# A change to a kernel

A Trainium2 kernel in raw Bass. Each change is traced through the code before it is run; then its result is given, and at the end why.

## The inputs

From the reference program:

~~~python
D_MODEL = 2048
BATCH = 1
SEQ = 256
DEPTH = 2
N_A = DEPTH // 2
N_B = DEPTH - N_A
SSM_WIDTH = D_MODEL
SSM_GROUP = 16
SSM_GROUPS = SSM_WIDTH // SSM_GROUP
SSM_STATE = 64
N_HEADS = 16
N_KV = 4
HPG = N_HEADS // N_KV
HEAD_DIM = D_MODEL // N_HEADS
ATT_WIDTH = N_HEADS * HEAD_DIM
N_BRANCH = 3
CMP_LEN = 32
CMP_STRIDE = 16
SEL_LEN = 64
SEL_TOPK = 16
WINDOW = 512
WIN_QBLOCK = 128
SEL_QCHUNK = 32
SEL_BONUS = 1e3
NEG = -1e30
EPS = 1e-6
DEPTH_2 = 1
GDN_HEADS = 8
GDN_HEAD_DIM = 128
GDN_WIDTH = GDN_HEADS * GDN_HEAD_DIM
GDN_CONV = 4
GDN_CHUNK = 64
MOBA_HEADS = 8
MOBA_HEAD_DIM = 128
MOBA_WIDTH = MOBA_HEADS * MOBA_HEAD_DIM
MOBA_BLOCK = 256
MOBA_TOPK = 3
MOBA_Q_CHUNK = 16
REL_BUCKETS = 32
REL_MAX_DIST = 2048
D_FF = ((8 * D_MODEL // 3 + 255) // 256) * 256
PROJ_SPLITS = (GDN_WIDTH,) * 4 + (GDN_HEADS,) * 2 + (MOBA_WIDTH,) * 3 + (D_MODEL,) * 2
D_PROJ = sum(PROJ_SPLITS)
RMS_EPS = 1e-6
NEG_INF = -1e30
_drawn_inputs = setup_inputs
def setup_inputs(seed=0):
    out = dict(first_inputs(seed))
    for name, value in second_inputs(seed + 1).items():
        if name != "x":
            out[name + "_2"] = value
    return out
def setup_inputs(seed=0):
    import zlib
    import numpy as np
    out = dict(_drawn_inputs(seed))
    spreads = {}
    factors = {'norm_g': 8.0,
     'mod_b': 8.0,
     'ssm_lam_re': 8.0,
     'ssm_b_glu': 8.0,
     'kv_norm_g': 8.0,
     'kv_mod_b': 8.0,
     'cmp_pe': 8.0,
     'cmp_b1': 8.0,
     'cmp_b2': 26.499,
     'q_norm_w_2': 6.084,
     'k_norm_w_2': 5.703}
    for name, (base, spread) in spreads.items():
        noise = np.random.default_rng([zlib.crc32(name.encode()), seed]).standard_normal(out[name].shape)
        drawn = base * np.exp(spread * noise) if base else spread * noise
        out[name] = __import__('jax').numpy.asarray(drawn.astype(out[name].dtype))
    for name, factor in factors.items():
        out[name] = (out[name] * factor).astype(out[name].dtype)
    return out
~~~

## The kernel

This version passes the check below. Parts that the changes do not touch are left out, as marked.

~~~python
import math
from contextlib import ExitStack
import numpy as np
import concourse.bass as bass
import concourse.mybir as mybir
F32 = mybir.dt.float32
ALU = mybir.AluOpType
ACT = mybir.ActivationFunctionType
AX_X = mybir.AxisListType.X
ds = bass.ds
P = 128
T = 256
# ... lines 13 to 20 left out
STILES = G * N // P
SBLOCKS = STILES // 4
# ... lines 23 to 37 left out
COLS = [("final_g", 16), ("mix_g", 16), ("ffn_g", 16), ("conv_w", 96), ("q_norm", 1), ("k_norm", 1), ("o_norm", 1),
        ("c", 16), ("norm_g", 32), ("mod_b", 128), ("kv_norm_g", 16), ("ssm_d", 16), ("b_glu", 16),
# ... lines 40 to 56 left out
MIXED = ("u", "z", "glu", "out", "kv", "q")
# ... lines 58 to 60 left out
ROWS = ("mod0", "z")
# ... lines 62 to 76 left out
TURNS = {n: 4 * k for k, n in enumerate(m for m in MIXED if m not in ROWS)}
def build(nc, t):
    ctx = ExitStack()
    with ctx:
# ... lines 81 to 102 left out
        mod = sb("mod", [P, 128])
# ... lines 104 to 112 left out
        def col(name, lo=0, n=None):
            o, m = COL[name]
            return cols[:, o + lo:o + lo + (m - lo if n is None else n)]
# ... lines 116 to 119 left out
        def A(k, lo=0, n=512):
            return aux[:, 512 * k + lo:512 * k + lo + n]
# ... lines 122 to 125 left out
        SH0, SC0, GT0, KSH, KSC, SH1, SC1, GT1 = (mod[:, 16 * k:16 * k + 16] for k in range(8))
# ... lines 127 to 161 left out
        def stream_mod0(sp):
            for m in range(2):
                n, tile = mod0_slot(m)
                load(sp, n, 0, whole("mod", tile))
            for step in range(STEPS):
                for m in (2 * step + 2, 2 * step + 3):
                    if m < MOD0:
                        n, tile = mod0_slot(m)
                        load(sp, n, 0, whole("mod", tile))
# ... lines 171 to 174 left out
        def sp_u_rest(sp):
# ... lines 176 to 183 left out
            def pair_load(p):
                for x, (n, r) in enumerate(mod_slots("u", p // 2, p % 2)):
                    load(sp, n, r, whole("mod", 2 * PAIRS["u"] + 2 * p + x))
# ... lines 187 to 191 left out
                dense_load(p)
                pair_load(p)
        def stream_mixed(sp, name, src, mod_src):
            with sp.Fori(0, COUNT[name] // 8) as i:
                def rows(p):
                    for x, (n, r) in enumerate(mod_slots(name, i, p)):
                        load(sp, n, r, mod_src(i, 2 * PAIRS[name] + 2 * p + x))
                for p in range(2):
                    for k in (2 * p, 2 * p + 1):
                        n, r = place(name, i, k)
                        load(sp, n, r, src(i, k))
                        if k % 2 == 0:
                            rows(p)
        def tiles_of(name, count=SLOT):
            view = t["t_" + name]
            def src(i, k):
                from_ = view[k:k + 1] if isinstance(i, int) and i == 0 else view[ds(4 * i + k, 1)]
                return (lambda slot: slot[:, 0:count]), from_.rearrange("o p n -> (o p) n")
            return src
        def steps(eng, name, body, count=None):
            count = DENSE[name] if count is None else count
            if count // 4 > 1:
                with eng.Fori(0, count // 4) as i:
                    for k in range(4):
                        body(i, k)
            else:
                for k in range(count - count % 4):
                    body(0, k)
            for k in range(count - count % 4, count):
                body(0, k)
        def place(name, i, k):
            return (BASE[name] + 4 * (k // 2) + 3 * (k % 2), 2 * i) if name in MIXED else (BASE[name] + k, i)
        def mod_slots(name, i, k):
            if name == "u":
                return [(BASE[name] + 2 * k + x, i) for x in range(2)]
            return [(BASE[name] + 4 * k + (2 - x if name == "q" else 1 + x), 2 * i) for x in range(2)]
        def slot_ready(pe, name, i, k):
            n, r = place(name, i, k)
            wait_landed(pe, n, r)
            wait_free(pe, n, r)
            return n % RING
        def dense(pe, name, act, kd=KD, ready=None):
            def body(i, k):
                s = slot_ready(pe, name, i, k)
                w = ring[:, s, :].rearrange("p (j n) -> p j n", n=SLOT_COLS)
                for f in range(2):
                    for j in range(kd):
                        if ready and k == 0 and f == 0 and j % ready[2] == 0:
                            pe.wait_ge(ready[0], ready[1] + j // ready[2] + 1)
                        last = nc.tensor.matmul(bank[s][:, T * f:T * f + T], w[:, j, P * f:P * f + P], act[:, j, :],
                                                start=j == 0, stop=j == kd - 1)
                last.then_inc(products, 1)
            if name not in TURNS:
                steps(pe, name, body)
                return
            pairs = DENSE[name] // 2
            for m in range(DENSE[name]):
                body(m // 4, m % 4)
                if m % 2 == 0 and m:
                    mod_columns(pe, name, (m // 2 - 1) // 2, (m // 2 - 1) % 2)
            mod_columns(pe, name, (pairs - 1) // 2, (pairs - 1) % 2)
        def pe_u_tile(step, o):
            w = ring[:, slice_slot(step) % RING, 0:SLOT // 2].rearrange("p (j n) -> p j n", j=2)
            for j in range(2):
                last = nc.tensor.matmul(bank[o // 2][:, T * (o % 2):T * (o % 2) + T], w[:, j, P * o:P * o + P],
                                        hT[:, 2 * step + j, :], start=step == 0 and j == 0 and o % 2 == 0,
                                        stop=step == STEPS - 1 and j == 1 and o % 2 == 1)
            if step == STEPS - 1 and o % 2:
                last.then_inc(products, 1)
            elif o == 7:
                last.then_inc(slot_free[slice_slot(step) % RING], 1)
        def pe_u_rest(pe):
            for m in range(4):
                pe.wait_ge(u_in[m % 2], 16 * (m // 2 + 1))
                pe.wait_ge(u_drained, m + 1)
                w = U_ROOMS[m % 2].rearrange("p (j n) -> p j n", n=SLOT_COLS)
                for f in range(2):
                    for j in range(KD):
                        last = nc.tensor.matmul(bank[m][:, T * f:T * f + T], w[:, j, P * f:P * f + P], hT[:, j, :],
                                                start=j == 0, stop=j == KD - 1)
# ... lines 272 to 278 stand in the diff
                if m == 3:
                    act.nop().then_inc(slot_free[(BASE["u"] - 1) % RING], 1)
                act.wait_ge(params_in, 16 * N_PARAMS)
                nc.scalar.activation(u_all[:, 2 * m:2 * m + 2, :], bank[m % 4][:].rearrange("p (f n) -> p f n", f=2),
                                     ACT.Copy).then_inc(u_drained, 1)
        def dense_slot(pe, name, i, k, act, ready=None):
            s = slot_ready(pe, name, i, k)
            w = ring[:, s, :].rearrange("p (j n) -> p j n", n=SLOT_COLS)
            for f in range(2):
                for j in range(KD):
                    if ready and f == 0 and j % QUARTER == 0:
                        pe.wait_ge(ready[0], ready[1] + j // QUARTER + 1)
                    last = nc.tensor.matmul(bank[s][:, T * f:T * f + T], w[:, j, P * f:P * f + P], act[:, j, :],
                                            start=j == 0, stop=j == KD - 1)
            last.then_inc(products, 1)
        def dense_piece(s, act, first, count):
            w = ring[:, s, :].rearrange("p (j n) -> p j n", n=SLOT_COLS)
            for m in range(first, first + count):
                f, j = m // KD, m % KD
                last = nc.tensor.matmul(bank[s][:, T * f:T * f + T], w[:, j, P * f:P * f + P], act[:, j, :],
                                        start=j == 0, stop=j == KD - 1)
            if first + count == 2 * KD:
                last.then_inc(products, 1)
        def dense_rows(pe, name, act):
            def body(i, k):
                s = slot_ready(pe, name, i, k)
                w = ring[:, s, :].rearrange("p (j n) -> p j n", n=SLOT_COLS)
                for f in range(TT):
                    for j in range(KD):
                        last = nc.tensor.matmul(bank[s][:, T * f:T * f + T], act[:, j, P * f:P * f + P], w[:, j, :],
                                                start=j == 0, stop=j == KD - 1)
                last.then_inc(products, 1)
            steps(pe, name, body)
# ... lines 312 to 317 stand in the diff
            for n, r in slots:
                wait_landed(dve, n, r)
            s0, s1 = (n % RING for n, _ in slots)
            for j in range(KD):
                at = slice(SLOT_COLS * j, SLOT_COLS * j + SLOT_COLS)
                w, a = ring[:, s0:s1 + 1:s1 - s0, at], acc[:, k % 2]
                if j == 0:
                    nc.vector.tensor_scalar(a, w, c_act[:, j:j + 1], None, ALU.mult)
                else:
                    nc.vector.scalar_tensor_tensor(a, w, c_act[:, j:j + 1], a, ALU.mult, ALU.add)
                if j < KD - 1:
                    dve.drain()
            dve.drain().then_inc(acc_ready, 1)
            for s in (s0, s1):
# ... lines 332 to 338 stand in the diff
                for f in range(2):
                    last = nc.tensor.matmul(column(x, f), ACC[name][:, k % 2, x, P * f:P * f + P], ones[:, 0:1],
                                            start=True, stop=True)
            last.then_inc(acc_used, 1)
        def dve_mods(dve, name):
            with dve.Fori(0, 2) as i:
                for k in range(2):
                    mod_pair(dve, name, i, k)
            dve_mod_bias(dve, name)
# ... lines 348 to 354 stand in the diff
            for a in range(KD // 4):
                for q in range(4):
                    j = 4 * a + q
                    last = nc.tensor.matmul(out[32 * q:32 * q + 32, :], c_act[:, j:j + 1].to_broadcast([P, 32]), w[:, j, :],
                                            start=a == 0, stop=a == KD // 4 - 1)
            last.then_inc(rows_ready_m, 1)
        def mod_row_columns(stage, dst):
            for f in range(2):
                last = nc.tensor.matmul(dst[:, f:f + 1], stage[:, P * f:P * f + P], sel[:], start=True, stop=True)
            last.then_inc(cols_ready, 1)
        def product_ready(act, name, i, k):
            act.wait_ge(products, 4 * i + PBASE[name] + k + 1)
            act.wait_ge(params_in, 16 * N_PARAMS)
            n, r = place(name, i, k)
            return n % RING
        def loop_wait(act, sem, value):
            act.wait_ge(sem, value)
            act.wait_ge(params_in, 16 * N_PARAMS)
        def drain_to(act, name, dst, func=ACT.Copy, scale=1.0):
            def body(i, k):
                s = product_ready(act, name, i, k)
                at = slice(2 * k, 2 * k + 2) if isinstance(i, int) else ds(8 * i + 2 * k, 2)
                nc.scalar.activation(dst[:, at, :], bank[s][:].rearrange("p (f n) -> p f n", f=2), func,
                                     scale=scale).then_inc(slot_free[s], 1)
            steps(act, name, body)
        def wait_drained(eng, name):
            n = BASE[name] + COUNT[name] - 1
            eng.wait_ge(slot_free[n % RING], n // RING + 2)
        SQUARES = {"out": (1, B(1), None), "o": (9, B(0), B(3)), "out2": (17, B(1), None)}
        def act_mean_square(act, sq):
            act.wait_ge(x_ready, 1)
            nc.scalar.activation(sq, xT[:].rearrange("p j n -> p (j n)"), ACT.Square).then_inc(sq_ready, 1)
            act_root(act, 0)
        def act_root(act, k):
            act.wait_ge(ms_ready, k + 1)
            nc.scalar.activation(rstd[:], A(0, 0, T), ACT.Sqrt, scale=1.0 / D, bias=eps[:]).then_inc(std_ready, 1)
        def pe_mean_square(pe, sq):
            pe.wait_ge(sq_ready, 1)
            for j in range(KD):
                last = nc.tensor.matmul(A(0, 0, T), ones[:], sq[:, T * j:T * j + T], start=j == 0, stop=j == KD - 1)
            last.then_inc(ms_ready, 1)
        sq_sum = [W[:, 1024:1536], W[:, 1536:2048]]
        def pool_squares(pool, name):
            first, *rooms = SQUARES[name]
            rooms = [room for room in rooms if room is not None]
            pool.wait_ge(ms_ready, SUMS[name])
            pool.wait_ge(sq_ready, first + 1)
            for n in range(len(rooms)):
                nc.gpsimd.memset(sq_sum[n], 0.0)
            pool.drain()
            def body(i, k):
                pool.wait_ge(sq_ready, 4 * i + first + k + 1)
                for n, room in enumerate(rooms):
                    x = sq_sum[n].rearrange("p (f n) -> p f n", f=2)
                    nc.gpsimd.tensor_tensor(x, x, tiles(room)[:, ds(8 * i + 2 * k, 2), :], ALU.add)
                pool.drain().then_inc(sum_ready, 1)
            steps(pool, name, body, 8)
        SUMS = {"out": 1, "o": 2, "out2": 3}
        sum_ready = sem("sum_ready")
        def pe_residual(pe, name, act, ready):
            dense(pe, name, act, ready=ready)
            pe.wait_ge(sum_ready, 8 * SUMS[name])
            for n in range(1 if SQUARES[name][2] is None else 2):
                for f in range(2):
                    last = nc.tensor.matmul(A(n, 0, T), ones[:], sq_sum[n][:, T * f:T * f + T], start=f == 0, stop=f == 1)
            last.then_inc(ms_ready, 1)
        def act_residual(act, name, dst, k):
            first, sq, sq_gain = SQUARES[name]
            o = COL["final_g"][0]
            def body(i, k):
                s = product_ready(act, name, i, k)
                at = ds(8 * i + 2 * k, 2)
                to, from_ = dst[:, at, :], bank[s][:].rearrange("p (f n) -> p f n", f=2)
                if name == "out":
                    to = to.rearrange("p f (c s) -> p f s c", s=2)
                    from_ = bank[s][:].rearrange("p (f s c) -> p f s c", f=2, s=2)
                nc.scalar.activation(to, from_, ACT.Copy).then_inc(slot_free[s], 1)
                loop_wait(act, x_ready, 4 * i + first + k + 1)
                last = nc.scalar.activation(tiles(sq)[:, at, :], xT[:, at, :], ACT.Square)
                if sq_gain is not None:
# ... lines 435 to 564 left out
        def dve_residual(dve, name, out, gate):
            def body(i, k):
                if name in TURNS and k % 2 == 0:
# ... lines 568 to 581 left out
            if name in TURNS:
# ... lines 583 to 799 left out
        def act_start(act):
            for k in range(RING):
                act.nop().then_inc(slot_free[k], 1)
            act.wait_ge(cols_in, 48)
            nc.scalar.activation(c_act[:], col("c"), ACT.Silu).then_inc(c_ready, 1)
# ... lines 805 to 814 left out
        def pe_mod0(pe):
            pe.nop().then_inc(acc_used, 2)
# ... lines 817 to 852 left out
            pe.wait_ge(bT_kept, SBLOCKS)
# ... lines 854 to 862 left out
        def dve_norm0(dve, step):
# ... lines 864 to 866 left out
            nc.vector.tensor_tensor(SH0[:, at], A(1, first, 2), col("mod_b", first, 2), ALU.add)
            nc.vector.tensor_tensor(SC0[:, at], A(1, 16 + first, 2), col("mod_b", 16 + first, 2), ALU.add)
            dve.drain()
            nc.vector.scalar_tensor_tensor(gain[:, at], SC0[:, at], 1.0, col("norm_g", first, 2), ALU.add, ALU.mult)
# ... lines 871 to 907 left out
        bu_used = sem("bu_used")
# ... lines 909 to 926 left out
        def dve_ssm_params(dve):
            lr, li = col("lam_re"), col("lam_im")
# ... lines 929 to 983 left out
        def dve_ssm_matrices(dve):
# ... lines 985 to 1006 left out
            v.nop().then_inc(bb_ready, 1)
            scaled(CA_RE, CA_IM, C_RE, C_IM, t3, t2, lambda: dve_norm0(dve, 2))
        def pe_transposed(pe, b):
# ... lines 1010 to 1021 left out
            if b == SBLOCKS - 1:
# ... lines 1023 to 1027 left out
            dve.wait_ge(k0_ready, 1)
            nc.vector.tensor_copy(K0, A(2))
            dve.drain()
            nc.vector.tensor_tensor(K0, K0, A(3), ALU.subtract)
            dve.drain()
        def planes(x):
            return x.rearrange("p (k r n) -> p k r n", k=4, r=2)
        def both(x):
            return x.rearrange("p (k o n) -> p k o n", k=4, o=1).to_broadcast([P, 4, 2, P])
        def act_trig(act, b):
            act.wait_ge(frac_ready, b + 1)
            if b > 1:
                act.wait_ge(turned, b - 1)
                act.wait_ge(z_sined, b - 1)
            nc.scalar.activation(NSIN[b % 2], PH, ACT.Sin, scale=-TURN)
            nc.scalar.activation(COS[b % 2], PH, ACT.Sin, scale=TURN / 2)
            act.drain()
            nc.scalar.activation(COS[b % 2], COS[b % 2], ACT.Square)
            act.drain()
            nc.scalar.activation(COS[b % 2], COS[b % 2], ACT.Copy, scale=-2.0, bias=1.0).then_inc(trig_ready, 1)
        def z_place(b):
            m = b // 2
            i, k = m // 4, m % 4
            n, r = place("z", i, k)
            return i, k, n, m, *row_place(m)
        z_rows = bank[1][:]
        def row_place(m):
            return BASE["z"] + 4 * (m % 4 // 2) + 1 + m % 2, 2 * (m // 4)
        def act_ssm(act):
            def finish(b):
                act.wait_ge(ysum_ready, b + 1)
                nc.scalar.activation(u_all[:, b, :], u_all[:, b, :], ACT.Gelu_apprx_tanh).then_inc(y_kept, 1)
            for b in range(SBLOCKS):
                if b + 1 < SBLOCKS:
                    act_trig(act, b + 1)
                if b:
                    finish(b - 1)
                if b % 2:
                    i, k, n, m, row, turn = z_place(b)
                    s = product_ready(act, "z", i, k)
                    nc.scalar.copy(z_all[:, 2 * m:2 * m + 2, :],
                                   bank[s][:].rearrange("p (f n) -> p f n", f=2)).then_inc(slot_free[s], 1)
                    act.wait_ge(rows_ready_m, MOD0 + m + 1)
                    act.wait_ge(cols_ready, MOD0 + m)
                    nc.scalar.copy(rstd[:], z_rows[:, 0:SLOT_COLS]).then_inc(slot_free[row % RING], 1)
            finish(SBLOCKS - 1)
            act.drain()
            nc.scalar.activation(B(1), B(1), ACT.Silu).then_inc(z_kept, 1)
        def pe_ssm(pe):
            def inputs(b):
                pe.wait_ge(bu_used, b + 1)
                for r in range(2):
                    for s in range(2):
                        for k in range(4):
                            rows = slice(32 * k, 32 * k + 32)
                            at = P * (2 * s + r)
                            last = nc.tensor.matmul(A(k, P * r, P), BT[rows, b, at:at + P], u_all[rows, b, P * s:P * s + P],
                                                    start=s == 0, stop=s == 1)
                last.then_inc(bu_ready, 1)
            def outputs(b):
                pe.wait_ge(turned, b + 1)
                pe.wait_ge(z_sined, b + 1)
                if b:
                    pe.wait_ge(ysum_ready, b)
                y = bank[2][:, 0:T]
                zc, zs = planes(ZC), planes(ZS)
                for k in range(4):
                    rows = slice(32 * k, 32 * k + 32)
                    nc.tensor.matmul(y[rows, 0:P], K0[rows, 32 * b:32 * b + 32], u_all[rows, b, 0:P], start=True, stop=False)
                for m, (c, z, r) in enumerate(((CA_RE, zc, 0), (CA_RE, zs, 1), (CA_IM, zs, 0), (CA_IM, zc, 1))):
                    for k in range(4):
                        rows, at = slice(32 * k, 32 * k + 32), 32 * (4 * b + k)
                        nc.tensor.matmul(y[rows, 1:P], c[:, at:at + 32], z[:, k, r, 0:P - 1], start=False, stop=m == 3)
                for m, (c, z, r) in enumerate(((C_RE, zc, 0), (C_RE, zs, 1), (C_IM, zs, 0), (C_IM, zc, 1))):
                    for k in range(4):
                        rows, at = slice(32 * k, 32 * k + 32), 32 * (4 * b + k)
                        last = nc.tensor.matmul(y[rows, P:2 * P], c[:, at:at + 32], z[:, k, r, :], start=m == 0, stop=m == 3)
                last.then_inc(y_ready, 1)
            pe.wait_ge(u_drained, 8)
            inputs(0)
# ... lines 1108 to 1114 stand in the diff
                    slot_ready(pe, "z", i, k)
                dense_piece(n % RING, hT, KD * (b % 2), KD)
                if b % 2 == 0:
                    if m:
                        old, old_turn = row_place(m - 1)
                        wait_free(pe, old + RING, old_turn)
                        mod_row_columns(rstd[:], z_rows[:, 256 + 2 * m - 2:256 + 2 * m])
# ... lines 1122 to 1127 stand in the diff
        def dve_turns(dve, b):
            dve.wait_ge(turns_ready, b + 1)
            nc.vector.tensor_scalar(ROUNDED, PH, ROUND, ROUND, ALU.add, ALU.subtract).then_inc(rounded, 1)
        def dve_ssm(dve):
            v = nc.vector
            def finish(b):
# ... lines 1134 to 1140 stand in the diff
                w = aux[:].rearrange("p (k x n) -> p k x n", k=4, x=4)[:, :, 0:2, :]
                co, si = COS[b % 2], NSIN[b % 2]
                dve.wait_ge(trig_ready, b + 1)
                dve.wait_ge(bu_ready, b + 1)
                dve.wait_ge(frac_ready, min(b + 2, SBLOCKS))
                v.tensor_tensor(ms, w, both(si), ALU.mult)
                if b > 1:
                    dve.wait_ge(z_sined, b - 1)
                v.tensor_tensor(z, w, both(co), ALU.mult).then_inc(bu_used, 1)
                dve.drain()
                v.tensor_tensor(z[:, :, 0, :], z[:, :, 0, :], ms[:, :, 1, :], ALU.subtract)
                v.tensor_tensor(z[:, :, 1, :], z[:, :, 1, :], ms[:, :, 0, :], ALU.add)
                dve.drain()
                for k in range(4):
                    m = mag2[:, 4 * b + k:4 * b + k + 1].to_broadcast([P, P])
                    for r in range(2):
                        v.tensor_tensor_scan(z[:, k, r, :], m, z[:, k, r, :], 0.0, ALU.mult, ALU.add)
                if b + 2 < SBLOCKS:
                    dve_turns(dve, b + 2)
                dve.drain()
                if b:
                    finish(b - 1)
                co3 = co.rearrange("p (k n) -> p k n", k=4)
                v.tensor_tensor(zc[:, :, 0, :], z[:, :, 0, :], co3, ALU.mult)
                v.scalar_tensor_tensor(zc[:, :, 1, :], z[:, :, 1, :], -1.0, co3, ALU.mult, ALU.mult)
                dve.drain().then_inc(turned, 1)
            finish(SBLOCKS - 1)
        def dve_z_bias(dve):
            dve.wait_ge(cols_ready, MOD0 + 8)
            at = 4 * PAIRS["z"]
            nc.vector.tensor_tensor(mod[:, at:at + 16], z_rows[:, 256:272], col("mod_b", at, 16), ALU.add)
            dve.drain()
        def pool_ssm(pool):
            g = nc.gpsimd
            def turns_of(b):
                if b:
                    pool.wait_ge(trig_ready, b)
                f = turns[:, 4 * b:4 * b + 4].rearrange("p (a o) -> p a o", o=1).to_broadcast([P, 4, P])
                even = cst("iota").rearrange("p (o c s) -> p o s c", o=1, s=2)[:, :, 0, :].to_broadcast([P, 4, P])
                g.tensor_tensor(PH.rearrange("p (k n) -> p k n", k=4), f, even, ALU.mult)
                pool.drain().then_inc(turns_ready, 1)
                pool.wait_ge(rounded, b + 1)
                g.tensor_tensor(PH, PH, ROUNDED, ALU.subtract).then_inc(frac_ready, 1)
            pool.wait_ge(angle_ready, 1)
            pool.wait_ge(x_in, 32)
            pool.wait_ge(h_ready, 4)
            for b in range(2):
                turns_of(b)
            for b in range(SBLOCKS):
                if b + 2 < SBLOCKS:
                    turns_of(b + 2)
                pool.wait_ge(turned, b + 1)
                if b:
                    pool.wait_ge(y_ready, b)
                g.tensor_tensor(planes(ZS), planes(Z[b % 2]), both(NSIN[b % 2]), ALU.mult)
                pool.drain().then_inc(z_sined, 1)
        def act_glu(act):
            s_all = tiles(B(2))
            def body(i, k):
                s = product_ready(act, "glu", i, k)
                for f in range(2):
                    at = 2 * k + f
                    o = COL["b_glu"][0] + at
                    last = nc.scalar.activation(s_all[:, ds(8 * i + at, 1), :].rearrange("p a n -> p (a n)"),
                                                bank[s][:, T * f:T * f + T], ACT.Sigmoid,
                                                bias=cols[:, ds(8 * i + o, 1)])
                last.then_inc(slot_free[s], 1)
            steps(act, "glu", body)
        def dve_glu(dve):
            for s in range(DENSE["glu"]):
                if s % 2 == 0:
                    mod_pair(dve, "glu", s // 4, s // 2 % 2)
                if s == 0:
                    dve_z_bias(dve)
                    dve.wait_ge(yz_ready, 1)
                n, r = place("glu", s // 4, s % 4)
                dve.wait_ge(slot_free[n % RING], r + n // RING + 2)
                nc.vector.tensor_tensor(B(2, 512 * s, 512), B(2, 512 * s, 512), B(1, 512 * s, 512),
                                        ALU.mult).then_inc(glu_ready, 1)
            dve_mod_bias(dve, "glu")
        def pool_glu(pool):
            pool.wait_ge(y_kept, SBLOCKS)
# ... lines 1223 to 1260 left out
        def dve_norm1(dve):
            dve_rstd(dve, 1)
            dve_modulated(dve, tiles(B(0)), col("kv_norm_g"), KSC, KSH)
            dve_mods(dve, "kv")
            dve_modulated(dve, hT[:], col("norm_g", 16, 16), SC1, SH1)
# ... lines 1266 to 1272 left out
        def dve_cmp_in(dve):
            wait_drained(dve, "kv")
            for k, src in ((0, KC), (1, VC)):
                for h in range(2):
                    pe_ = col("pe", 32 * k + 16 * h, 16)
# ... lines 1278 to 1296 left out
        def act_cmp(act):
            for k in range(2):
                s = product_ready(act, "cmp", 0, k)
                nc.scalar.activation(hid[:, k, :], bank[s][:, 0:60], ACT.Gelu_apprx_tanh,
                                     bias=col("cmp_b1", k, 1)).then_inc(hid_act, 1)
                act.wait_ge(hid_act, k + 1)
                act.nop().then_inc(slot_free[s], 1)
            act.wait_ge(cmp_out, 1)
            nc.scalar.activation(kcT, A(1, 0, 60), ACT.Identity, bias=col("cmp_b2", 0, 1)).then_inc(kc_kept, 1)
# ... lines 1306 to 1486 left out
        def dve_attend(dve):
# ... lines 1488 to 1490 left out
            v.nop().then_inc(o_used, 1)
# ... lines 1492 to 1616 left out
        def dve_final0(dve):
# ... lines 1618 to 1634 left out
            dve_modulated(dve, xT[:], col("final_g"), None, None, signal=False)
# ... lines 1636 to 1686 left out
        def dve_conv(dve, it):
# ... lines 1688 to 1691 left out
            cw = col("conv_w").rearrange("p (j k) -> p j k", k=4)
# ... lines 1693 to 1977 left out
        def dve_scan(dve):
            v = nc.vector
            v.nop().then_inc(oh_kept, 1)
# ... lines 1981 to 2052 left out
        def dve_norms(dve):
            v = nc.vector
            v.tensor_scalar(q_scaled, col("q_norm"), SCALE, None, ALU.mult)
# ... lines 2056 to 2062 left out
            for s in range(2):
# ... lines 2064 to 2070 left out
                v.scalar_tensor_tensor(r, r, (q_scaled, col("k_norm"))[s], aux[:], ALU.mult, ALU.mult).then_inc(norm_used, 1)
# ... lines 2072 to 2075 left out
            v.scalar_tensor_tensor(x, x, col("o_norm"), aux[:], ALU.mult, ALU.mult).then_inc(norm_used, 1)
# ... lines 2077 to 2446 left out
        def _(sp):
            sp_start(sp)
            mod_tiles = tiles_of("mod")
# ... lines 2450 to 2454 left out
            sp.wait_ge(y_kept, SBLOCKS)
# ... lines 2456 to 2485 left out
        def _(pe):
# ... lines 2487 to 2490 left out
            pe.wait_ge(y_kept, SBLOCKS)
# ... lines 2492 to 2554 left out
            pe.wait_ge(o_used, MB0 + len(MB) + 1)
            pe_mix(pe)
            pe.wait_ge(mix_ready, 1)
            pe_late_residual(pe, "out2", tiles(B(0)), o_halves, OUT2_H)
            pe_ffn(pe)
        @block.scalar
        def _(act):
            act_start(act)
            act_ssm_params(act)
            act_mean_square(act, B(2))
            act_mod0(act)
            act_u(act, 0)
            act_trig(act, 0)
            act_u(act, 4)
            act_ssm(act)
            act_glu(act)
            act_residual(act, "out", tiles(B(3)), 1)
            act_kv(act)
            act_cmp(act)
            drain_to(act, "q", q_all, ACT.Copy, SCALE)
            act_gates_raw(act)
            act_zc(act)
            act_attend(act)
            act_late_residual(act, "o", tiles(B(2)), 2)
            act_final0(act)
            for s in range(LCOUNT["gdn"]):
                act_raw(act, s)
                if s == AHEAD - 1:
                    act_beta_raw(act)
                if s == AHEAD:
                    act_beta(act)
                    act_conv(act, 0)
                if s == 3:
                    act_beta_cum(act)
                    act_beta_wide(act, 0)
                if s == 4:
                    act_beta_wide(act, 1)
                    act_beta_exps(act)
                    act_conv(act, 1)
                    act_decay(act)
                if s == 5:
                    act_qk_roots(act, 0)
                    act_qk_roots(act, 1)
                if s == 6:
                    act_conv(act, 2)
                if s == 7:
                    act_qk_roots(act, 2)
                    act_conv(act, 3)
                if s == 8:
                    act_qk_roots(act, 3)
            act_conv(act, 4)
            act_conv(act, 5)
            for s in range(LCOUNT["za"]):
                late_drain(act, "za", s, two_tiles(za, s), ACT.Silu)
            act_qkb(act)
            act_scan(act)
            act_norms(act)
            for s in range(1, LCOUNT["gb"]):
                late_keep(act, "gb", s)
                late_act(act, "gb", s - 1, two_tiles(gb_all, s - 1), ACT.Sigmoid)
            late_act(act, "gb", 3, two_tiles(gb_all, 3), ACT.Sigmoid)
            act_moba(act)
            act_mix(act)
            act_late_residual(act, "out2", tiles(B(2)), 3)
            act_ffn(act)
        @block.gpsimd
        def _(pool):
            pool_ssm(pool)
            pool_glu(pool)
            pool_squares(pool, "out")
            pool_attend(pool)
            pool_squares(pool, "o")
            pool_squares(pool, "out2")
        @block.vector
        def _(dve):
            dve_start(dve)
            dve_ssm_params(dve)
            dve.wait_ge(c_ready, 1)
            dve_ssm_matrices(dve)
            for step in range(3, STEPS):
# ... lines 2635 to 2640 stand in the diff
            dve_glu(dve)
            dve.wait_ge(x_again, 32)
            dve_residual(dve, "out", tiles(B(3)), GT0)
            dve_norm1(dve)
            dve_cmp_in(dve)
            dve_cmp(dve)
            dve_mods(dve, "q")
            dve_zc(dve)
            dve_attend(dve)
            nc.vector.tensor_tensor(gain[:], col("final_g"), col("mix_g"), ALU.mult)
            dve_late_residual(dve, "o", tiles(B(1)), o_halves, tiles(B(2)), GT1, gain)
            dve_final0(dve)
            dve_fold_beta(dve)
            dve_conv(dve, 0)
            dve_beta(dve)
            dve_conv(dve, 1)
            dve_beta_sums(dve)
            dve_decay(dve)
            dve_conv(dve, 2)
            dve_qk(dve, 0)
            dve_qk(dve, 1)
            dve_conv(dve, 3)
            dve_qk(dve, 2)
            dve_qk(dve, 3)
            dve_heads(dve)
            dve_conv(dve, 4)
            dve_conv(dve, 5)
            dve_solve(dve)
            dve_scan(dve)
            dve_norms(dve)
            dve_qkb(dve)
            dve_moba(dve)
            dve_mix(dve)
            dve_late_residual(dve, "out2", tiles(B(0)), o_halves, tiles(B(2)), None, col("ffn_g"))
            dve_ffn(dve)
def constants():
    i = np.arange(P)
    con = {
        "ident": np.eye(P),
        "causal": np.concatenate([np.zeros((P, P)), np.where(i[None, :] <= i[:, None], 0, NEG)], 1),
        "cum": (i[:, None] // CH == i[None, :] // CH) & (i[:, None] <= i[None, :]),
        "same": i[:, None] // CH == i[None, :] // CH,
        "decay_neg": np.where((i[:, None] // CH == i[None, :] // CH) & (i[:, None] <= i[None, :]), 0, NEG),
        "strict": i[:, None] % CH < np.arange(CH)[None, :],
    }
    tok = np.arange(TT)[None, :, None] * P + i[:, None, None]
    seen = (np.arange(NCMP) * CMP_STRIDE + CMP_LEN - 1)[None, None, :] <= tok
    con["cmp_neg"] = np.where(seen, 0, NEG).reshape(P, -1)
    con["cmp_one"] = seen.reshape(P, -1)
    flips = np.concatenate([con["ident"][::-1], con["causal"][::-1, P:]], 1).astype(np.float32)
    con["iota"] = np.broadcast_to(np.arange(T), (P, T))
    con = np.concatenate([np.asarray(con[n], np.float32) for n, _ in CONSTS], 1)
    eye = np.zeros((P, 16, CH), np.float32)
    for p in range(P):
        for c in range(16):
            eye[p, c, 16 * (p % 4) + c] = 1
    dist = np.maximum(T - 1 - np.arange(512), 0)
    d = dist.astype(np.float32)
    ratio = np.log(np.maximum(d, np.float32(16)) / np.float32(16)) / np.float32(math.log(2048 / 16))
    large = np.minimum(16 + (ratio * np.float32(16)).astype(np.int32), 31)
    bucket = np.where(dist < 16, dist, large)
    onehot = (np.arange(32)[:, None] == bucket[None, :]).astype(np.float32)
    return np.ascontiguousarray(con), eye, onehot, flips
def ring_tiles(x, w_qg, w_in, kv):
    def cut(w):
        return w.reshape(-1, P, w.shape[1] // SLOT_COLS, SLOT_COLS).transpose(2, 1, 0, 3).reshape(w.shape[1] // SLOT_COLS, P, -1)
    def part(w, first, name):
        return cut(w[:, first:first + SLOT_COLS * (COUNT | LCOUNT)[name]])
    z_first = D + 48
    zs = cut(w_qg[:, z_first + D:z_first + 3 * D])
    return {
        "mod": cut(np.concatenate([x["mod_w"][0], x["kv_mod_w"], x["mod_w"][1]], 1)),
        "uk": x["ssm_w_in"][0][:, 0:D // 2].reshape(STEPS, 2, P, D // 2).transpose(0, 2, 1, 3).reshape(STEPS, P, -1),
        "u": cut(x["ssm_w_in"][0][:, D // 2:D]), "z": cut(x["ssm_w_in"][0][:, D:2 * D]),
        "glu": cut(x["ssm_w_glu"][0]), "out": cut(x["ssm_w_out"][0]),
        "kv": cut(kv[:, 0:D]), "kvrow": part(kv, D, "kvrow"),
        "cmp": x["cmp_w1"].reshape(2, CMP_LEN, P, P).transpose(0, 2, 1, 3).reshape(2, P, -1),
        "q": cut(w_qg[:, 0:D]), "zc": part(w_qg, z_first, "zc"),
        "zs": zs.reshape(2, 4, 2, P, SLOT).swapaxes(0, 1).reshape(16, P, SLOT),
        "o": cut(x["nsa_w_o"][0]), "gdn": part(w_in, 0, "gdn"), "za": part(w_in, 3072, "za"),
# ... lines 2721 to 2726 left out
def lay_out(x):
# ... lines 2728 to 2732 left out
    packed = {
        "c": feat(x["c"]), "norm_g": feat(x["norm_g"]),
        "mod_b": feat(np.concatenate([x["mod_b"][0], x["kv_mod_b"], x["mod_b"][1]])),
# ... lines 2736 to 2773 left out
def kernel(**inputs):
# ... lines 2775 to 2777 left out
    arrays = lay_out(inputs)
# ... lines 2779 to 2782 left out
~~~

## The check

Each version is built for the chip and then run in the instruction-level simulator with its race detector on. The run must end, and the outputs must be finite and agree with the reference within bounds. A version can fail by a data race, a semaphore race, a deadlock, NaN or inf, wrong values, a read of memory that it has not written, or a refusal by the build. The simulator fills memory that was never written with NaN and refuses most reads of bytes that still belong to an earlier tile.

## Change 1, to the kernel above

~~~diff
--- before.py
+++ after.py
@@ -272,7 +272,6 @@
                 last.then_inc(products, 1)
                 if m:
                     mod_columns(pe, "u", (m - 1) // 2, (m - 1) % 2)
-            mod_columns(pe, "u", 1, 1)
         def act_u(act, first):
             for m in range(first, first + 4):
                 act.wait_ge(products, m + 1)
@@ -312,6 +311,7 @@
         ACC = {n: (B(1, 0, 1024) if n == "q" else E[:, 0:1024] if n == "u" else E[:, 1024:2048])
                .rearrange("p (b x n) -> p b x n", b=2, x=2) for n in TURNS}
         MOD_BANK = {n: 2 + k % 2 for k, n in enumerate(TURNS)}
+        MOD_AT = {n: T if n == "u" else 0 for n in TURNS}
         def mod_pair(dve, name, i, k):
             slots, acc = mod_slots(name, i, k), ACC[name]
             dve.wait_ge(acc_used, 2 * i + TURNS[name] + k + 1)
@@ -332,7 +332,7 @@
                 nc.vector.nop().then_inc(slot_free[s], 1)
         def mod_columns(pe, name, i, k):
             def column(x, f):
-                at = 512 * MOD_BANK[name] + 4 * k + 2 * x + f
+                at = 512 * MOD_BANK[name] + MOD_AT[name] + 4 * k + 2 * x + f
                 return aux[:, slice(8 * i + at, 8 * i + at + 1) if isinstance(i, int) else ds(8 * i + at, 1)]
             pe.wait_ge(acc_ready, 2 * i + TURNS[name] + k + 1)
             for x in range(2):
@@ -348,7 +348,7 @@
         def dve_mod_bias(dve, name):
             dve.wait_ge(acc_used, TURNS[name] + 6)
             at = 4 * PAIRS[name]
-            nc.vector.tensor_tensor(mod[:, at:at + 16], A(MOD_BANK[name], 0, 16), col("mod_b", at, 16), ALU.add)
+            nc.vector.tensor_tensor(mod[:, at:at + 16], A(MOD_BANK[name], MOD_AT[name], 16), col("mod_b", at, 16), ALU.add)
             dve.drain()
         def mod_rows(n, out):
             w = ring[:, n % RING, :].rearrange("p (j n) -> p j n", n=SLOT_COLS)
@@ -1108,7 +1108,7 @@
             for b in range(SBLOCKS):
                 if b:
                     outputs(b - 1)
-                if b + 1 < SBLOCKS:
+                if b and b + 1 < SBLOCKS:
                     inputs(b + 1)
                 i, k, n, m, row, turn = z_place(b)
                 if b % 2 == 0:
@@ -1122,6 +1122,9 @@
                     wait_landed(pe, row, turn)
                     wait_free(pe, row, turn)
                     mod_rows(row, z_rows[:, 0:SLOT_COLS])
+                if b == 0:
+                    mod_columns(pe, "u", 1, 1)
+                    inputs(1)
             outputs(SBLOCKS - 1)
             wait_free(pe, row + RING, turn)
             mod_row_columns(rstd[:], z_rows[:, 256 + 14:256 + 16])
@@ -1134,7 +1137,6 @@
                 dve.wait_ge(y_ready, b + 1)
                 v.scalar_tensor_tensor(u_all[:, b, :], u_all[:, b, :], col("ssm_d", b, 1), bank[2][:, 0:T],
                                        ALU.mult, ALU.add).then_inc(ysum_ready, 1)
-            v.nop().then_inc(bu_used, 1)
             dve_turns(dve, 1)
             for b in range(SBLOCKS):
                 z, ms, zc = planes(Z[b % 2]), planes(MS), planes(ZC)
@@ -2635,6 +2637,7 @@
                 dve_norm0(dve, step)
             nc.vector.nop().then_inc(h_ready, 4)
             dve_k0(dve)
+            nc.vector.nop().then_inc(bu_used, 1)
             dve_turns(dve, 0)
             dve_mods(dve, "u")
             dve_ssm(dve)
~~~

### Trace

1. The hunks in order.
- `pe_u_rest`: the closing `mod_columns(pe, "u", 1, 1)` goes. It touches `acc_ready`, `acc_used` and the aux bank `MOD_BANK["u"]`.
- `MOD_AT`: a new dict, 256 for "u" and 0 for the others.
- `mod_columns`: the column index gains `MOD_AT[name]`.
- `dve_mod_bias`: its PSUM read moves to `A(MOD_BANK[name], MOD_AT[name], 16)`.
- `pe_ssm`: `inputs(1)` leaves the head of trip 0. After trip 0's `mod_rows` come `mod_columns(pe, "u", 1, 1)` and `inputs(1)`.
- `dve_ssm`: the `bu_used` nop goes.
- Vector block: the nop now stands after `dve_k0`, before `dve_turns(dve, 0)` and `dve_mods(dve, "u")`.

2. Addresses. `MIXED` less `ROWS` is u, glu, out, kv, q, so `TURNS` is 0, 4, 8, 12, 16 and `MOD_BANK` is 2, 3, 2, 3, 2. For u the column is 512*2 + 256 + 8i + 4k + 2x + f. That gives 1280 for the first and 1280 + 8 + 4 + 2 + 1 = 1295 for the last. `A(2, 256, 16)` is aux 1280 to 1295, exactly the same columns, inside aux bank 2. The other names add 0 and keep their places. Both sides of the move agree.

3. Does `inputs(0)` now overwrite columns of u already written? It writes `A(k, P * r, P)` with r in 0, 1, so columns 0 to 255 of each aux bank. Columns of pairs (0,0), (0,1), (1,0) sit at 256 to 267 and stay. DVE reads the inputs through `[:, :, 0:2, :]` of a four-way split of 512, which is columns 0 to 255 too. At offset 0 the data would have been lost, so the new offset is what allows the new order.

4. Accumulate bits. The input group in one bank runs s=0 with `start=True`, then s=1 with `start=False`. Can a `start=True` of `mod_columns` fall between them? PE completes matmuls in program order, and `mod_columns(1,1)` stands after all of `inputs(0)` and before all of `inputs(1)`. The earlier three stand in `pe_u_rest`. The Trainium skill's PSUM page says that a start clears the bank's bits on the written quadrants but leaves the data. So `inputs(0)` clears the bits of columns 256 to 267 and `mod_columns(1,1)` clears those of 0 to 255, and neither region gets a later accumulating matmul without its own start. Reading such data is normal in this kernel: `z_rows[:, 256:272]` collects eight column pairs while later `mod_rows` starts clear that bank. No accumulation is broken.

5. `acc_used` and `acc_ready` counts. PE gives 2 by the nop, and each `mod_columns` gives 1. `mod_pair` of u waits for 2i + k + 1.
- (0,0): 1, (0,1): 2, (1,0): 3, (1,1): 4.
- `pe_u_rest` runs columns (0,0) at m=1, (0,1) at m=2, (1,0) at m=3, reaching 5. The fourth pair needs only 4.
- `dve_mod_bias` waits for 0 + 6, met by the moved call.
- That call waits `acc_ready` 2 + 0 + 1 + 1 = 4, given by the fourth `mod_pair`.
The first glu pair waits for 5, its columns follow the moved call in PE order, and totals are unchanged.

6. Does trip 0 of `pe_ssm` deadlock? PE waits `u_drained` 8, then `bu_used` 1. That increment used to follow `dve_mods`, which would now wait on PE for `acc_used` 6: a cycle. The nop's new place before `dve_mods(dve, "u")` opens it. `slot_ready(pe, "z", 0, 0)` needs place BASE["z"], and the row tile needs BASE["z"] + 1. With four ring slots and eight u tiles ahead, these reuse the slots of the u pair (1,0), which DVE frees after `acc_used` 3, already met. Even the slots of pair (1,1) need only `acc_used` 4. Some lines of `sp_u_rest` are left out; no printed stream wait uses `acc_used`. PE then reaches the moved columns.

7. Then `inputs(1)` waits `bu_used` 2. DVE must pass `dve_mod_bias` (6, now met), `dve_turns(dve, 1)`, and trip 0's waits: `trig_ready` 1, `bu_ready` 1 from `inputs(0)`, `frac_ready` 2. The last comes from the pool's `turns_of(1)`, needing `trig_ready` 1 and `rounded` 2. ACT's `act_trig(act, 0)` needs only `frac_ready` 1. None of these needs `inputs(1)`. DVE trip 0 increments `bu_used` to 2 and PE goes on.

8. Later trips. At b=1 PE runs `outputs(0)` (`turned` 1, `z_sined` 1), then `inputs(2)` with `bu_used` 3 from DVE trip 1. DVE trip 1 waits `bu_ready` 2, already given at the end of trip 0. A middle trip, b=7, has `inputs(8)` waiting for 9, given by DVE trip 7. At b=15 the guard is false. `inputs` runs for 0, 1, then 2 to 15: sixteen times, in order. DVE increments `bu_used` 1 + 16 times, as before.

9. Bank conflicts with the earlier `inputs(0)`. It writes all four aux banks while DVE may be in the u pairs. `mod_pair` reads ring and writes `E`, both SBUF. The preceding DVE reader of aux is `dve_k0`: `tensor_copy(K0, A(2))`, drain, then a subtract from `A(3)`, then `dve.drain()`. Is the nop a true completion signal? The PSUM page warns that a trailing nop is not one but a drain is; the drain stands directly ahead of this nop, so both reads are over. The `A(1)` reads of `dve_norm0` lie further back on DVE.

10. The other direction: DVE's bias read of bank 2 against PE writes. The read starts after `acc_used` 6, attached to the last matmul of the moved call. PE's next aux write is `inputs(1)`, held by `bu_used` 2, an increment of a DVE instruction after the bias read and its `dve.drain()`. While the moved call itself writes bank 2, DVE is either in `mod_pair` or held at the wait for 6; it cannot have begun reading the inputs, since `dve_ssm` follows. Closed by `dve.wait_ge(acc_used, TURNS[name] + 6)`.

11. SBUF lifetime of the accumulator `E[:, 512:1024]`, now read later by PE. Could scan buffers overlay it? DVE's own `ms`, `z`, `zc` writes follow the wait for 6. Pool's `ZS` write follows `turned` 1. `act_trig(act, 1)` needs `frac_ready` 2, thus `rounded` 2, thus DVE past the bias. `act_trig(act, 0)` and the first `PH` writes did not wait for the accumulators before the change either. Storage lines for `E` are left out, but every possible printed scan writer after that is ordered. ACT's z copy comes at b=1 after `turned` 1.

12. Operands are legal: one-column fp32 matmul outputs in PSUM, and the bias add has one PSUM input. `BT` has its own wait `bT_kept`, and `u_all` its wait `u_drained` 8, so the earlier `inputs(0)` reads finished data. After `dve_k0`, `K0` is read only by `outputs`, after `turned`.

13. Weighing: no fault is found. The riskiest access is the moved column write and its bias read in aux bank 2 beside live scan inputs. Columns 256 up separate the data, `acc_used` 6 orders the read, and `bu_used` 2 holds the next PE write. What remains is what the omitted lines around `sp_u_rest` and the `E` layout might hold. The forecast is that the version passes.

Verdict before the run: it passes the check (chance of passing: 89 in 100).

### Result

The version passed the check.

## Why change 1 passed

A near version deadlocked:

~~~text
DeadlockException: Deadlock detected!
simulate(): machine quiescent with 45 timeline(s) still parked — deadlock:
  core 0 I-11203: parked on SemWait { wait: SyncWait { sync_type: semaphore, id: 153, ant_name: Some("frac_ready"), wait_mode: sem_ge_imm, wait_value: Some(2), wait_reg: None }, receive_overhead_ns: 8 }
  core 0 I-12916: parked on SemWait { wait: SyncWait { sync_type: semaphore, id: 160, ant_name: Some("rounded"), wait_mode: sem_ge_imm, wait_value: Some(2), wait_reg: None }, receive_overhead_ns: 35 }
[cut]
~~~

From that version to this one:

~~~diff
--- before.py
+++ after.py
@@ -1138,5 +1138,4 @@
                 v.scalar_tensor_tensor(u_all[:, b, :], u_all[:, b, :], col("ssm_d", b, 1), bank[2][:, 0:T],
                                        ALU.mult, ALU.add).then_inc(ysum_ready, 1)
-            v.nop().then_inc(bu_used, 1)
             dve_turns(dve, 1)
             for b in range(SBLOCKS):
@@ -2639,4 +2638,5 @@
             nc.vector.nop().then_inc(h_ready, 4)
             dve_k0(dve)
+            nc.vector.nop().then_inc(bu_used, 1)
             dve_turns(dve, 0)
             dve_mods(dve, "u")
~~~

The easiest place to break was the start of `pe_ssm`. The removed line in `pe_u_rest` means that the fourth u column call, `mod_columns(pe, "u", 1, 1)`, now follows `inputs(0)` on PE. `inputs(0)` waits for `bu_used` 1. On DVE, `dve_mods(dve, "u")` ends in `dve_mod_bias`, which waits for `acc_used` 0 + 6. PE's nop gives 2 and the first three calls give 3, so the count stands at 5 until the moved call.

In the near version the first `bu_used` increment stood inside `dve_ssm`, after `dve_mods`. PE waited on DVE and DVE on PE. The passing version issues it after `dve_k0` and before `dve_mods`, and that line opens the cycle. The guard `if b and b + 1 < SBLOCKS` keeps `inputs(1)`, which needs `bu_used` 2, behind the moved call too.

The part of the message shown here, which is cut, does not include the two cycle members. The waits it shows are likely victims: `frac_ready` 2 is likely `act_trig(act, 1)`, and `rounded` 2 is Pool's `turns_of(1)`. Both need `dve_turns(dve, 1)`, which stands after `dve_mods`. The rule comes from the code: a semaphore increment must not stand behind a wait that its waiter can meet only past its own wait for that increment.

The early increment is safe for aux because the drain that ends `dve_k0` stands just ahead; the Trainium skill's PSUM page names a drain as the standalone barrier.

The trace in hindsight. The forecast was right. Step 6 decided it: it found that the old nop place made "a cycle" and that the new one opens it; step 7 carried the check on to `bu_used` 2. The near version's deadlock confirms the cycle of step 6. Step 6 rested on lines left out for "four ring slots" and for where the z slots fall, and step 11 on the unseen layout of `E`. The pass settles in the simulator that PE reaches the moved call and that no race was reported on the accumulator; it settles nothing about the chip, which was not run.

To carry over. When a call that feeds one engine's wait is moved behind another wait on its own engine, check that the increment for that other wait is issued before the first engine's wait, and, if it rides on a nop, that a wait or an explicit drain covers the earlier reads it releases.
